# A change to a kernel

A Trainium2 kernel in raw Bass. Each change is traced through the code before it is run; then its result is given, and at the end why.

## The inputs

From the reference program:

~~~python
D_MODEL = 1024
BATCH = 1
SEQ = 512
DEPTH = 2
HEAD_DIM = 64
ROT_DIM = HEAD_DIM // 4
ROPE_THETA = 500000.0
NORM_EPS = 1e-6
Q_BLOCK = 128
D_FF = 2816
SB_HEADS = 4
NSA_HEADS = 8
NSA_GROUPS = 2
NSA_HPG = NSA_HEADS // NSA_GROUPS
NSA_CMP_LEN = 32
NSA_CMP_STRIDE = 16
NSA_CMP_HIDDEN = 2 * HEAD_DIM
NSA_SEL_LEN = 64
NSA_SEL_N = 16
NSA_WINDOW = 512
NSA_FORCED_SCORE = 1.0e4
DSA_HEADS = 4
DSA_IDX_HEADS = 8
DSA_IDX_DIM = 32
DSA_IDX_ROT = DSA_IDX_DIM // 4
DSA_TOPK = 256
SB_W = SB_HEADS * HEAD_DIM
NSA_QW = NSA_HEADS * HEAD_DIM
NSA_KVW = NSA_GROUPS * HEAD_DIM
DSA_QW = DSA_HEADS * HEAD_DIM
IN_WIDTHS = (SB_W, SB_W, SB_W,
             NSA_QW, NSA_KVW, NSA_KVW, NSA_KVW, NSA_KVW, NSA_KVW, NSA_KVW, 3 * NSA_HEADS,
             DSA_QW, HEAD_DIM, HEAD_DIM, DSA_IDX_HEADS * DSA_IDX_DIM, DSA_IDX_DIM, DSA_IDX_HEADS)
D_IN = sum(IN_WIDTHS)
DEPTH_2 = 1
HEADS_PER_GROUP = 8
DILATED_GROUPS = ((128, 1), (512, 4), (2048, 16))
N_GROUPS = len(DILATED_GROUPS)
def setup_inputs(seed=0):
    out = dict(first_inputs(seed))
    for name, value in second_inputs(seed + 1).items():
        if name != "x":
            out[name + "_2"] = value
    return out
def setup_inputs(seed=0):
    import zlib
    import numpy as np
    out = dict(_drawn_inputs(seed))
    spreads = {}
    factors = {'ffn1_norm': 2.922,
     'nsa_q_norm': 8.0,
     'nsa_k_norm': 8.0,
     'dsa_q_norm': 8.0,
     'dsa_k_norm': 8.0,
     'ffn2_norm': 4.012,
     'b_glu_2': 24.033,
     'b_conv_ln_2': 24.805,
     'rel_bias_table_2': 8.0,
     'g_pre_mix_2': 8.0,
     'b_dw_2': 31.689,
     'g_conv_ln_2': 8.0,
     'b_conv_out_2': 37.349,
     'g_post_mix_2': 8.0,
     'g_pre_ffn_2': 7.27,
     'g_post_ffn_2': 8.0}
    for name, (base, spread) in spreads.items():
        noise = np.random.default_rng([zlib.crc32(name.encode()), seed]).standard_normal(out[name].shape)
        drawn = base * np.exp(spread * noise) if base else spread * noise
        out[name] = jnp.asarray(drawn.astype(out[name].dtype))
    for name, factor in factors.items():
        out[name] = (out[name] * factor).astype(out[name].dtype)
    return out
~~~

## The kernel

This version passes the check below. Parts that the changes do not touch are left out, as marked.

~~~python
import math
from contextlib import ExitStack
import numpy as np
import concourse.bass as bass
from concourse import mybir
P = 128
F32 = mybir.dt.float32
F32R = mybir.dt.float32r
ALU = mybir.AluOpType
ACT = mybir.ActivationFunctionType
AX = mybir.AxisListType
D, S, L = 1024, 512, 2
KD = D // P
TB = S // P
DFF = 2816
FT = DFF // P
# ... lines 17 to 19 left out
UNIT = 8 * P
SLOTS = 4
AHEAD = 3
FFN_UNITS = 2 * FT + KD * 3
HD, G, SB_H = 64, 2, 4
STRIDE, NC = 16, 32
IDX_D = 32
GATE = 2 * HD
SMALL = GATE + 24 + 8
QS = HD ** -0.5
NG, NH2, CW = 3, 8, 31
CU = S + CW - 1
BW = 640
# ... lines 33 to 36 left out
class Place:
    def __init__(self, nc, start):
        self.nc, self.at, self.most = nc, start, start
    def tensor(self, name, cols, dtype=F32):
        t = self.nc.alloc_sbuf_tensor_at(name, [P, cols], dtype, offset=self.at)
        self.at += -(-cols * 4 // 32) * 32
        assert self.at <= 229368, (name, self.at)
        return t
def program(nc, A, out, layers=L, dumps=()):
    n_units = A["units"].shape[0]
    fixed = Place(nc, 16512)
    x = fixed.tensor("x", KD * S)
# ... lines 49 to 58 stand in the diff
    eps_col = fixed.tensor("eps_col", 2)
    val = [fixed.tensor(f"val{i}", S) for i in range(2)]
    sq = [fixed.tensor(f"sq{i}", S) for i in range(2)]
# ... lines 62 to 72 left out
    mix = Place(nc, arena)
    o_t = mix.tensor("o_t", KD * S)
    rs_full = mix.tensor("rstd_full", S)
    part3 = Place(nc, mix.at)
    o_hi = part3.tensor("o_hi", KD * S, F32R)
    o_lo = part3.tensor("o_lo", KD * S, F32R)
# ... lines 79 to 90 stand in the diff
    gn = part1.tensor("mixer_gains", A["mixer_gains"].shape[2])
    xc_hi = [part1.tensor(f"xc_hi{i}", S + STRIDE, F32R) for i in range(4)]
# ... lines 93 to 98 left out
    part2 = Place(nc, mix.at)
    sb_z = part2.tensor("sb_z", 1280)
    sb_a = part2.tensor("sb_a", 1280)
    relu, neg_s = val, sq
# ... lines 103 to 114 stand in the diff
    top8 = part2.tensor("top8", 8)
    neg_m = part2.tensor("neg_m", 80)
# ... lines 117 to 124 stand in the diff
    def pe_t(q):
        return gn[:, 1408 + q * STRIDE:1408 + (q + 1) * STRIDE]
# ... lines 127 to 160 left out
    neg_m3 = blk.tensor("neg_m3", 8)
    neg_m2, den2, rden2 = (blk.tensor(n, 32) for n in ("neg_m2", "den2", "rden2"))
# ... lines 163 to 168 stand in the diff
    def tile(t, k, n=S):
        return t[:, k * n:(k + 1) * n]
    bank = [nc.alloc_psum_tensor(f"bank{i}", [P, S], F32) for i in range(8)]
    o_bank = bank[5][:, 256:256 + HD]
    sem = nc.alloc_semaphore
    loaded, gains_loaded, consts_loaded = sem("x_loaded"), sem("gains_loaded"), sem("constants_loaded")
    raw_full = [sem(f"raw_full{s}") for s in range(SLOTS)]
    unit_hi, unit_lo, unit_used = sem("unit_hi_done"), sem("unit_lo_done"), sem("unit_used")
    arrived, released = sem("arrived"), sem("released")
    passed = sem("passed")
# ... lines 179 to 189 stand in the diff
    nums = [v.num for v in s.values()]
    assert nums == list(range(nums[0], nums[0] + len(nums)))
    phase_sems = range(nums[0], nums[-1] + 1)
    def fence(e, f):
        e.drain().then_inc(arrived, 1)
        if e is nc.gpsimd:
            e.wait_ge(arrived, 4 * f + 4)
            e.sem_inc(passed, 1)
            e.sem_clear(phase_sems)
            e.drain().then_inc(released, 1)
        e.wait_ge(released, f + 1)
# ... lines 201 to 208 stand in the diff
        nc.vector.tensor_tensor(w_lo[u % SLOTS][:], raw[u % SLOTS][:], w_hi[u % SLOTS][:].bitcast(F32),
                                ALU.subtract).then_inc(unit_lo, 1)
    def three(out_ap, w_h, w_l, r_h, r_l, first, last):
        nc.tensor.matmul(out_ap, w_h, r_h, start=first, stop=False)
        nc.tensor.matmul(out_ap, w_h, r_l, start=False, stop=False)
        return nc.tensor.matmul(out_ap, w_l, r_h, start=False, stop=last)
    def unit_product(pe, r, u, dst, hi, lo, k0=0, n=8, first=True, last=True, late=None):
        pe.wait_ge(unit_lo, SLOTS * r + u + 1)
        for k in range(n):
            w = slice(k * P, (k + 1) * P)
            if late is not None and k == n - 1:
                pe.wait_ge(late, n)
            mm = three(dst, w_hi[u % SLOTS][:, w], w_lo[u % SLOTS][:, w], tile(hi, k0 + k), tile(lo, k0 + k),
                       first and k == 0, last and k == n - 1)
        mm.then_inc(unit_used, 1)
# ... lines 224 to 257 left out
            nc.scalar.activation(tile(h_hi, k), val[k % 2][:], ACT.Copy).then_inc(s["h_hi"], 1)
# ... lines 259 to 271 left out
        nc.scalar.activation(hk, xk, ACT.Copy, scale=gain).then_inc(s["h_hi"], 1)
# ... lines 273 to 276 left out
    def ffn_pe(pe, f, r, post=False):
# ... lines 278 to 289 left out
        rd = r + FT // 2
# ... lines 291 to 310 left out
        rd = r + FT // 2
# ... lines 312 to 330 left out
        nc.vector.tensor_copy(rs_ffn[:], bank[6][:]).then_inc(s["rs_out"], 1)
# ... lines 332 to 341 left out
                        nc.vector.tensor_tensor(silu[t][:], bank[t][:], rs_ffn[:], ALU.mult).then_inc(s["gate"], 1)
# ... lines 343 to 345 left out
                nc.vector.tensor_tensor(val[t][:], silu[t][:], bank[2 + t][:], ALU.mult).then_inc(s["up"], 1)
# ... lines 347 to 352 left out
        rd = r + FT // 2
# ... lines 354 to 401 left out
    def mix1_pe(pe, f, r):
# ... lines 403 to 430 left out
        for u in range(24, 32):
            kv, part = (u - 24) // 4, (u - 24) % 4
            pe.wait_ge(unit_lo, SLOTS * r + u + 1)
            pe.sem_inc(passed, 1)
            for i in range(8):
                pos, q = 8 * (part % 2) + i, 2 * kv + part // 2
                w = slice(i * P, (i + 1) * P)
                for xs, ws in ((xc_hi, w_hi), (xc_lo, w_hi), (xc_hi, w_lo)):
                    for g in range(G):
                        half = slice(64 * g, 64 * g + 64)
# ... lines 441 to 464 left out
    def mix1_act(act, f, r, l):
# ... lines 466 to 471 left out
        for u in range(32):
            def out_t(c, b):
                act.wait_ge(s["turned"], 4 * c + b + 1)
                src = bank[chunk_banks(c)[b]][:, 0:512].rearrange("p (j t) -> p j t", j=4)
                dst = heads_t[:, 4 * c * S:4 * (c + 1) * S].rearrange("p (j t) -> p j t", j=4)[:, :, b * P:(b + 1) * P]
                for lo, hi, scale in {0: ((0, 4, QS),), 1: ((0, 2, 1.0), (2, 4, QS)), 2: ((0, 4, 1.0),)}[c]:
                    a = nc.scalar.activation(dst[:, lo:hi, :], src[:, lo:hi, :], ACT.Copy, scale=scale)
                a.then_inc(s["t_out"], 1)
            for c in range(3):
# ... lines 481 to 488 stand in the diff
                act.wait_ge(s["pad"], 1)
                nc.scalar.activation(xc_hi[q][:, 0:S], val[q % 2][:], ACT.Copy).then_inc(s["x_hi"], 1)
            if u == 9:
                act.wait_ge(s["stat_rs"], 1)
                act.wait_ge(unit_used, SLOTS * r + u + 1 + 1)
# ... lines 494 to 531 left out
        for h in range(4):
            rows = slice(32 * h, 32 * h + 32)
# ... lines 534 to 539 left out
    def mix1_dve(dve, f, r):
# ... lines 541 to 547 left out
        nc.vector.tensor_copy(rs_full[:], bank[6][:]).then_inc(s["rs_out"], 1)
# ... lines 549 to 569 left out
        def normalise(q, z, rows, n, gain, cos, sin):
# ... lines 571 to 575 left out
            link(nc.vector.tensor_tensor(zv, zv, hrs[rows, 0:n].unsqueeze(2).to_broadcast([p, n, HD]), ALU.mult))
            link(nc.vector.tensor_tensor(z[rows, 0:n * HD], z[rows, 0:n * HD], gain, ALU.mult))
# ... lines 578 to 585 stand in the diff
                    dve.wait_ge(s["mixer_in"], 32)
# ... lines 587 to 622 left out
        rows = slice(0, NC)
        squares(12, kcn, rows, 2)
        normalise(12, kcn, rows, 2, gn[0:NC, 1152:1280], cos_c[0:NC, :], sin_c[0:NC, :]).then_inc(s["roped"], 1)
    def scores_q(tile_i, half, b):
# ... lines 627 to 633 stand in the diff
            c = ORDER[j % 4]
# ... lines 635 to 655 stand in the diff
        return bank[n % 2]
    SLOT_COUNT = JOBS + 5
    def pieces(b, j):
        bt, k = divmod(j - 6, 4)
# ... lines 660 to 662 left out
        for kb in range(b + 3):
            if kb <= b:
                seq.append(("turn", bt, kb))
            if kb >= 2:
                seq.append(("values", bt, kb - 2))
# ... lines 668 to 680 stand in the diff
                i = Z_MADE.index(slot)
                if i == 0 and h > 0:
                    pe.wait_ge(s["sb_out"], h)
                elif i > 0:
                    pe.wait_ge(s["sb_zm"], 3 * h + i)
# ... lines 686 to 702 left out
            if slot == PV_SLOT:
                pe.wait_ge(s["sb_w"], h + 1)
                for j in range(TB):
                    n = S - j * P
                    mm = nc.tensor.matmul(bank[6][:, j * P:S], v_nat[:, j * 512 + (h // 2) * P:j * 512 + (h // 2 + 1) * P],
                                          sb_z[:, SB_OFF[j]:SB_OFF[j] + n], start=(j == 0), stop=(j == 3))
                mm.then_inc(s["sb_o"], 1)
# ... lines 710 to 716 stand in the diff
                    pe.wait_ge(s["idx_relu"], 8 * (b - 1) + h - 3)
                rows = slice(32 * (h % 4), 32 * (h % 4) + 32)
                nc.tensor.matmul(bank[IDX_BANK[h % 4]][:, 0:n], heads_t[rows, (9 + h // 4) * S + b * P:(9 + h // 4) * S + (b + 1) * P],
                                 heads_t[rows, 11 * S:11 * S + n], start=True, stop=True).then_inc(s["idx_mm"], 1)
# ... lines 721 to 736 stand in the diff
            for g in range(G):
                mm = nc.tensor.transpose(bank[7][:, g * P:(g + 1) * P], cmp_p[:, g * P:(g + 1) * P], ident)
# ... lines 739 to 760 stand in the diff
            pe.wait_ge(s["scaled_p"], BATCHES * b + bt + 1)
            if turns[0] >= 2:
                pe.wait_ge(s["pt_out"], turns[0] - 1)
            for c in range(4):
                mm = nc.tensor.transpose(bank[2 + turns[0] % 2][:, c * P:(c + 1) * P], prob[bt % 2][:, c * S + kb * P:c * S + (kb + 1) * P], ident)
            mm.then_inc(s["job_tr"], 1)
            turns[0] += 1
# ... lines 768 to 787 stand in the diff
                            compressed_turn(b)
                        turn(b, bt, kb)
                    elif kind == "values":
# ... lines 791 to 798 stand in the diff
            if slot == EXP_SLOT:
                act.wait_ge(s["sb_zm"], 3 * (h + 1))
                nc.scalar.activation(sb_a[:], sb_z[:], ACT.Abs).then_inc(s["sb_abs"], 1)
                act.wait_ge(s["sb_abs"], h + 1)
                nc.scalar.activation(sb_a[:], sb_a[:], ACT.Exp, scale=-1.0).then_inc(s["sb_e"], 1)
# ... lines 804 to 809 left out
            elif slot == OUT_SLOT:
                act.wait_ge(s["sb_o"], h + 1)
                rows = slice(64 * (h % 2), 64 * (h % 2) + 64)
                nc.scalar.activation(o_t[rows, (h // 2) * S:(h // 2 + 1) * S], bank[6][rows, :], ACT.Copy).then_inc(s["sb_out"], 1)
        def index_relu(b, heads):
            for h in heads:
                q = 8 * (b - 1) + h
                act.wait_ge(s["idx_mm"], q + 1)
                if q >= 2:
                    act.wait_ge(s["idx_acc"], q - 1)
                nc.scalar.activation(relu[q % 2][:, 0:(b + 1) * P], bank[IDX_BANK[h % 4]][:, 0:(b + 1) * P], ACT.Relu).then_inc(s["idx_relu"], 1)
        def scale_probs(b, bt):
            act.wait_ge(s["coef"], BATCHES * b + bt + 1)
            for c in range(3):
# ... lines 824 to 832 stand in the diff
            act.wait_ge(s["cmp_sub"], b + 1)
            nc.scalar.activation(cmp_p[:], cmp_s[:], ACT.Exp).then_inc(s["cmp_exp"], 1)
            w = (b + 1) * P
# ... lines 836 to 842 stand in the diff
                        act.wait_ge(s["job_tr"], turns_before(b, max(bt - 1, 0)))
                    nc.scalar.activation(prob[bt % 2][:, c * S:c * S + w], neg_s[n % 2][:, 0:w], ACT.Exp, scale=-1.0,
                                         bias=neg_m[:, m:m + 1], accum_out=den[:, m:m + 1]).then_inc(s["job_exp"], 1)
                if j >= 5 and j % 4 == 1 and j // 4 <= BATCHES:
                    scale_probs(b, j // 4 - 1)
                for kind, bt, kb in pieces(b, j):
                    if kind != "turn":
                        continue
                    if bt == 0 and kb == 0:
# ... lines 852 to 854 left out
                        nc.scalar.activation(cmp_t[:], bank[7][:, 0:256], ACT.Copy).then_inc(s["cmp_pt"], 1)
                    t = turns[0]
                    act.wait_ge(s["job_tr"], t + 1)
                    if t >= 2:
                        act.wait_ge(s["job_pv"], t - 1)
# ... lines 860 to 884 stand in the diff
            steps[0] += 1
            ins.then_inc(s["dve_step"], 1)
            dve.wait_ge(s["dve_step"], steps[0])
        sm = small[:].rearrange("p (b c) -> p b c", b=TB)
        def stick(h, slot):
            if slot in Z_READ:
# ... lines 891 to 894 left out
                for j in STICK_BLOCKS[i]:
                    at, n, src = SB_OFF[j], S - j * P, SB_OFF[j] - 512 * i
                    if n > P:
                        nc.vector.tensor_copy(sb_z[:, at + P:at + n], bank[6][:, src + P:src + n])
                    ins = nc.vector.tensor_tensor(sb_z[:, at:at + P], bank[6][:, src:src + P], mask_strict, ALU.add)
# ... lines 900 to 908 left out
                nc.vector.tensor_tensor(sb_z[:, at:at + n], sb_z[:, at:at + n], bank[6][:, 0:n], ALU.subtract).then_inc(s["sb_d"], 1)
        def index_sum(b, heads):
            for h in heads:
                q, n = 8 * (b - 1) + h, (b + 1) * P
                dve.wait_ge(s["idx_relu"], q + 1)
                if h > 0:
                    dve.wait_ge(s["idx_acc"], q)
# ... lines 916 to 928 stand in the diff
            for g in range(G):
                last = nc.vector.tensor_tensor(cs[:, 4 * g:4 * g + 4, :], bank[(2, 7)[g]][:, 0:P].rearrange("p (h c) -> p h c", h=4),
# ... lines 931 to 939 left out
            gate = sm[:, b, GATE:GATE + 24].rearrange("p (h k) -> p k h", k=3)
            link(nc.vector.tensor_tensor(cmp_m[:, 8:16], cmp_m[:, 8:16], gate[:, 0, :], ALU.mult))
            cp = cmp_p[:].rearrange("p (h c) -> p h c", h=8)
            nc.vector.tensor_tensor(cp, cp, cmp_m[:, 8:16].unsqueeze(2).to_broadcast([P, 8, NC]), ALU.mult).then_inc(s["cmp_scaled"], 1)
            def weights(bt):
                m = place(b, bt)
                dve.wait_ge(s["job_exp"], m + 4)
                ins = nc.vector.reciprocal(coef[:, m:m + 4], den[:, m:m + 4])
                if bt < 4:
                    link(ins)
                    gates = gate[:, 1 + bt // 2, :].rearrange("p (g h) -> p g h", g=G)[:, :, 2 * (bt % 2):2 * (bt % 2) + 2]
                    both4 = coef[:, m:m + 4].rearrange("p (g h) -> p g h", g=G)
                    ins = nc.vector.tensor_tensor(both4, both4, gates, ALU.mult)
# ... lines 953 to 959 stand in the diff
                if q >= 2:
                    dve.wait_ge(s["job_exp"], q - 1)
# ... lines 962 to 966 left out
                if b > 0 and j < 16:
                    src = index_s if j == 0 else picked
                    link(nc.vector.max(top8[:, 0:8], src[:, 0:n]))
                    link(nc.vector.match_replace(picked[:, 0:n], top8[:, 0:8], src[:, 0:n], -3e38))
                    if j == 15:
                        link(nc.vector.tensor_scalar(mask_k[:, 0:n], picked[:, 0:n], -2e38, NEG, ALU.is_gt, ALU.mult))
# ... lines 973 to 1014 stand in the diff
                act.wait_ge(s["x_new"], 4 * i + t + 3)
                act.wait_ge(s["ssq_add"], 4 * i + t + 1)
                a = bass.ds(4 * i * S + t * S, S)
                nc.scalar.activation(sq[t % 2][:], x[:, a], ACT.Square).then_inc(s["sq"], 1)
                scaled_hi(act, x[:, a], h_hi[:, a], gains[:, bass.ds(gn_col + 4 * i + t, 1)])
# ... lines 1020 to 1055 stand in the diff
                dve.wait_ge(unit_used, SLOTS * (rd + i) + t + 1 + 1)
                a = bass.ds(4 * i * S + t * S, S)
                nc.vector.tensor_tensor(x[:, a], x[:, a], bank[6 + t % 2][:], ALU.add).then_inc(s["x_new"], 1)
# ... lines 1059 to 1065 stand in the diff
        for g in range(NG):
            lhs = bias_tab[0:33, g * NH2:(g + 1) * NH2]
# ... lines 1068 to 1083 left out
    def bias_copies_pool(pool, l):
        n = NG * NH2 // L
        pool.wait_ge(bias_made, 16 * NG)
        rows = bias_once[bass.ds(n * l, n)].unsqueeze(1).to_broadcast([n, P, BW])
# ... lines 1088 to 1097 left out
    def blk1_pe(pe, f, r):
# ... lines 1099 to 1114 left out
        def sc(n):
# ... lines 1116 to 1122 left out
            for g, (_, w) in enumerate(spans(b)[0]):
                half, t, q0 = qk_tile(p, h, 2 * g)
                _, _, k0 = qk_tile(p, h, 2 * g + 1)
# ... lines 1126 to 1143 left out
        def pv(n):
# ... lines 1145 to 1148 left out
            parts = [(at + kb * P, g, b + 1 - w // P + kb) for g, (at, w) in enumerate(spans(b)[0]) for kb in range(w // P)]
# ... lines 1150 to 1235 left out
        at = [0]
# ... lines 1237 to 1290 left out
                nc.vector.tensor_reduce(neg_m2[:, n:n + 1], neg_m3[:, 0:3], AX.X, ALU.min).then_inc(s["job_red"], 1)
# ... lines 1292 to 1360 left out
            nc.scalar.activation(tile(o_hi2, t), bank[t % 2][:], ACT.Copy).then_inc(s["o_hi"], 1)
# ... lines 1362 to 1370 left out
        for u, tiles in enumerate(((0, 1, 2), (3, 4, 5), (6, 7))):
# ... lines 1372 to 1408 left out
        dve.sem_inc(s["m_val"], 2)
        dve.sem_inc(s["branches"], 1)
# ... lines 1411 to 1413 left out
            nc.vector.tensor_tensor(tile(o_lo2, t), bank[t % 2][:], tile(o_hi2, t).bitcast(F32), ALU.subtract).then_inc(s["o_lo"], 1)
# ... lines 1415 to 1444 left out
                nc.vector.tensor_tensor(val[t % 2][:], part2_[0][:], part2_[1][:], ALU.add).then_inc(s["m_val"], 1)
                dve.wait_ge(s["m_hi"], 4 * i + t + 1)
                nc.vector.tensor_tensor(m_lo2[:, a], val[t % 2][:], m_hi2[:, a].bitcast(F32), ALU.subtract).then_inc(s["m_lo"], 1)
# ... lines 1448 to 1477 left out
    with nc.Block() as block:
        @block.sync
        def _(sp):
            sp.dma_start(cst[:], A["constants"]).then_inc(consts_loaded, 16)
            sp.dma_start(gains[:], A["gains"]).then_inc(gains_loaded, 16)
            sp.dma_start(x[:], A["x"]).then_inc(loaded, 16)
            for q in range(SLOTS):
# ... lines 1485 to 1491 stand in the diff
                sp.dma_start(out[:, k * S:(k + 1) * S], tile(x, k)).then_inc(stored, 16)
            sp.wait_ge(stored, 16 * KD)
        @block.tensor
        def _(pe):
            pe.sem_inc(unit_used, 1)
            bias_rows_pe(pe)
            pe.wait_ge(consts_loaded, 16)
            with pe.Fori(0, L) as l:
# ... lines 1500 to 1507 stand in the diff
            ffn_pe(pe, F2 + 2, R2 + 22, post=True)
        @block.scalar
        def _(act):
# ... lines 1511 to 1518 left out
            for u in range(AHEAD):
                split_hi(act, 0, u)
            with act.Fori(0, L) as l:
# ... lines 1522 to 1529 stand in the diff
            ffn_act(act, F2 + 2, R2 + 22, last=True)
        @block.vector
        def _(dve):
# ... lines 1533 to 1539 left out
            for u in range(AHEAD):
                split_lo(dve, 0, u)
            with dve.Fori(0, L) as l:
# ... lines 1543 to 1550 stand in the diff
            ffn_dve(dve, F2 + 2, R2 + 22, last=True)
        @block.gpsimd
        def _(pool):
# ... lines 1554 to 1569 left out
def whole_units(w):
    return column_tiles(w).reshape(-1, P, UNIT)
def gate_up_units(w):
    return w.reshape(KD, P, 2, FT, P).transpose(3, 2, 1, 0, 4).reshape(2 * FT, P, UNIT)
def down_units(w):
    tiles = column_tiles(w)
# ... lines 1576 to 1588 left out
def mixer_units(a, l):
    w, parts, at = a["w_in"][l], {}, 0
# ... lines 1591 to 1593 left out
        parts[name] = w[:, at:at + width]
# ... lines 1595 to 1598 left out
    heads = np.concatenate([nq] + [parts[n] for n in ("nks", "nkw", "dq", "dk", "dk", "iq", "ik", "ik", "ik", "ik")], 1)
    small = np.concatenate([parts[n] for n in ("dv", "dv", "gate", "iw")], 1)
# ... lines 1601 to 1610 stand in the diff
    aw = NG * NH2 * HD
# ... lines 1612 to 1687 left out
~~~

## The check

Each version is built for the chip and then run in the instruction-level simulator with its race detector on. The run must end, and the outputs must be finite and agree with the reference within bounds. A version can fail by a data race, a semaphore race, a deadlock, NaN or inf, wrong values, a read of memory that it has not written, or a refusal by the build. The simulator fills memory that was never written with NaN and refuses most reads of bytes that still belong to an earlier tile.

## Change 1, to the kernel above

~~~diff
--- before.py
+++ after.py
@@ -49,10 +49,10 @@
     h_hi_at = fixed.at
     h_hi = fixed.tensor("h_hi", KD * S, F32R)
     h_lo = fixed.tensor("h_lo", KD * S, F32R)
+    raw_at = fixed.at
     raw = [fixed.tensor(f"unit_raw{s}", UNIT) for s in range(SLOTS)]
-    w_hi_at = fixed.at
     w_hi = [fixed.tensor(f"unit_hi{s}", UNIT, F32R) for s in range(SLOTS)]
-    w_lo = [fixed.tensor(f"unit_lo{s}", UNIT, F32R) for s in range(SLOTS)]
+    w_lo = [nc.alloc_sbuf_tensor_at(f"unit_lo{s}", [P, UNIT], F32R, offset=raw_at + s * UNIT * 4) for s in range(SLOTS)]
     cst = fixed.tensor("constants", A["constants"].shape[1])
     gains = fixed.tensor("gains", A["gains"].shape[1])
     tiny = fixed.tensor("norm_small", 8)
@@ -79,12 +79,10 @@
     m_hi = part3.tensor("m_hi", KD * S, F32R)
     m_lo = part3.tensor("m_lo", KD * S, F32R)
     mc = mix.tensor("mixer_constants", A["mixer_constants"].shape[1])
-    heads_at = mix.at
     heads_t = mix.tensor("heads_t", 12 * S)
     v_nat = mix.tensor("v_nat", TB * 512)
     small = mix.tensor("small", TB * SMALL)
     sb_t = mix.tensor("sb_t", 4 * S)
-    kc_at = mix.at
     kc_t = mix.tensor("kc_t", NC)
     vc_blk = mix.tensor("vc_blk", G * 256)
     part1 = Place(nc, mix.at)
@@ -103,12 +101,7 @@
     index_s, picked, mask_k = ssq, val[0], val[1]
     prob = [part2.tensor(f"prob{i}", 4 * S) for i in range(2)]
     prob_t = [part2.tensor(f"prob_t{i}", S) for i in range(2)]
-    idle = Place(nc, w_hi_at)
-    qk_hi = idle.tensor("qk_hi", 9 * S, F32R)
-    qk_lo = nc.alloc_sbuf_tensor_at("qk_lo", [P, 9 * S], F32R, offset=heads_at)
-    kc_lo = nc.alloc_sbuf_tensor_at("kc_lo", [P, NC], F32R, offset=kc_at)
-    kc_hi = idle.tensor("kc_hi", NC, F32R)
-    assert idle.at <= w_hi_at + 8 * UNIT * 4
+    gate_z = [part2.tensor(f"gate_z{i}", S) for i in range(2)]
     cmp_s, cmp_t = (part2.tensor(n, 256) for n in ("cmp_s", "cmp_t"))
     cmp_p = cmp_s
     cmp_m = part2.tensor("cmp_m", 16)
@@ -117,8 +110,8 @@
     den = part2.tensor("den", 80)
     coef = part2.tensor("coef", 80)
     zsq2 = relu
-    sig = [part3.tensor(f"sig{i}", S) for i in range(3)]
-    part = [silu_tile for silu_tile in (part3.tensor(f"part{i}", S) for i in range(3))]
+    sig = [part3.tensor(f"sig{i}", 3 * S) for i in range(2)]
+    part = [part3.tensor(f"part{i}", 3 * S) for i in range(2)]
     norm_heads = (8, 8, 2)
     def w2(kv):
         return gn[:, 1280 + kv * HD:1280 + (kv + 1) * HD]
@@ -163,6 +156,7 @@
     o_bank_cols = slice(256, 256 + HD)
     y_mix = nc.alloc_sbuf_tensor_at("y_mix", [P, KD * S], F32, offset=c_hi_at)
     bias_once = nc.dram_tensor("bias_once", (NG * NH2, BW), F32, kind="Internal").ap()
+    gate_dram = nc.dram_tensor("gate_rows", (3 * KD, P, S), F32, kind="Internal").ap()
     bias_dram = nc.dram_tensor("bias_rows", (NG * NH2, P * BW), F32, kind="Internal").ap()
     def bc(name, i):
         return b2[:, B2[name][0] + i:B2[name][0] + i + 1]
@@ -179,11 +173,13 @@
     stored, x_final = sem("stored"), sem("x_final")
     bias_made, bias_stored = sem("bias_made"), sem("bias_stored")
     bias_in = [sem(f"bias_in{i}") for i in range(2)]
+    gate_stored = [sem(f"gate_stored{i}") for i in range(2)]
+    gate_in = [sem(f"gate_in{i}") for i in range(2)]
     s = {}
     for n in ("gains_in bias_tab_in bias_mm bias_out_a bias_out_v glu qk_out o_out conv job_parts mean centred c_norm c_val c_hi c_lo ya_out x_post y_norm "
               "stat_sum stat_std stat_rs stat_diag rstd h_f32 h_hi h_lo "
               "dve_step x_val x_hi x_lo pad sb_out v_out t_out turned roped small_out hid cmp_mm cmp_turned mixer_in zn head_sum head_std gates vcb_zero "
-              "job_red job_sc job_exp job_tr job_pv pt_out gate up gate_free rs_out hid_n hid_tr split_hi split_lo coef scaled_a scaled_p cmp_scaled sb_z sb_sp sb_c sb_w sb_o sb_d sb_zm sb_abs sb_e sb_ln idx_mm idx_relu idx_acc "
+              "job_red job_sc job_exp job_tr job_pv pt_out gate up gate_free rs_out hid_n hid_tr coef scaled_a scaled_p cmp_scaled sb_z sb_sp sb_c sb_w sb_o sb_d sb_zm sb_abs sb_e sb_ln idx_mm idx_relu idx_acc "
               "cmp_sc cmp_exp cmp_tr cmp_pt cmp_o cmp_sub merged_o o_hi o_lo o_tr sig branches part_sum m_val m_hi m_lo "
               "silu prod act_hi act_lo x_new sq zeroed ssq_add").split():
         s[n] = sem(n)
@@ -201,8 +197,6 @@
         e.sem_inc(passed, 1)
     def split_hi(act, r, u):
         act.wait_ge(raw_full[u % SLOTS], 16 * (r + u // SLOTS + 1))
-        if not isinstance(r, int) or r * SLOTS + u >= SLOTS:
-            act.wait_ge(unit_used, SLOTS * r + u - (SLOTS - 1) + 1)
         nc.scalar.activation(w_hi[u % SLOTS][:], raw[u % SLOTS][:], ACT.Copy).then_inc(unit_hi, 1)
     def split_lo(dve, r, u):
         dve.wait_ge(unit_hi, SLOTS * r + u + 1)
@@ -481,8 +475,7 @@
                 for b, at in enumerate((16, 16, 17, 18)):
                     if u == at + 4 * c:
                         out_t(c, b)
-            if u + AHEAD < 32:
-                split_hi(act, r, u + AHEAD)
+            split_hi(act, r, u + AHEAD)
             if u in (1, 2, 3, 4):
                 q = u - 1
                 act.wait_ge(s["x_val"], q + 1)
@@ -578,8 +571,7 @@
             return rope(z[rows, 0:n * HD], rows, n, HD, 8, cos, sin)
         every = slice(0, P)
         for u in range(32):
-            if u + AHEAD < 32:
-                split_lo(dve, r, u + AHEAD)
+            split_lo(dve, r, u + AHEAD)
             if u in (1, 2, 3, 4):
                 q = u - 1
                 if q == 0:
@@ -627,7 +619,12 @@
         return heads_t[half, tile_i * S + b * P:tile_i * S + (b + 1) * P]
     JOBS, BATCHES = 20, 5
     ORDER = (0, 2, 1, 3)
-    O_BANK = (4, 5, 4, 5, 7)
+    GATE_BANK = 5
+    GATES = 3 * KD
+    def gate_fill(b, j):
+        if j < 20:
+            return [(6 * b + j // 4, 2 * (j % 4)), (6 * b + j // 4, 2 * (j % 4) + 1)]
+        return [(6 * b + 5, j - 20)]
     def job(b, j):
         n, bt = (b + 1) * P, j // 4
         if bt < 4:
@@ -635,21 +632,18 @@
             half, t = slice(64 * (c // 2), 64 * (c // 2) + 64), 2 * (bt % 2) + c % 2
             key = (4 + bt // 2) * S
         else:
-            c = j % 4
-            half, t = slice(64 * (c % 2), 64 * (c % 2) + 64), 6 + c // 2
+            c = ORDER[j % 4]
+            half, t = slice(64 * (c // 2), 64 * (c // 2) + 64), 6 + c % 2
             key = 8 * S
         query = slice(t * S + b * P, t * S + (b + 1) * P)
-        return bt, c, ((qk_hi[half, query], qk_lo[half, query]), (qk_hi[half, key:key + n], qk_lo[half, key:key + n]))
-    def batch_values(bt, kb):
+        return bt, c, heads_t[half, query], heads_t[half, key:key + n]
+    def batch_values(bt, kb, g):
         if bt < 4:
-            v0 = SB_H * HD + (bt // 2) * P
-            return v_nat[:, kb * 512 + v0:kb * 512 + v0 + P]
-        return small[:, kb * SMALL:kb * SMALL + P]
-    def to_split():
-        tiles = [slice(3 * i * S, 3 * (i + 1) * S) for i in range(3)]
-        pairs = [(qk_hi[:, c], heads_t[:, c], qk_lo[:, c]) for c in tiles]
-        return pairs[:2] + [(kc_hi[:], kc_t[:], kc_lo[:])] + pairs[2:]
-    PASSES = ((0, 0), (0, 1), (1, 0))
+            v0 = kb * 512 + SB_H * HD + (bt // 2) * P + g * HD
+            return v_nat[:, v0:v0 + HD]
+        return small[:, kb * SMALL:kb * SMALL + HD]
+    def batch_out(bt):
+        return (7, 0) if bt == 4 else (4, (bt % 2) * 2 * P)
     def place(b, bt, c=0):
         return JOBS * b + 4 * bt + c
     def score_bank(n):
@@ -668,13 +662,23 @@
         if bt < 2:
             seq.append(("cmp", bt, 0))
         return seq[3 * k:3 * k + 3] if k < 2 else seq[6:]
-    IDX_BANK = (2, 4, 5, 7)
+    IDX_BANK = (2, 3, 4, 7)
     SB_OFF = {0: 0, 1: 512, 3: 896, 2: 1024}
     STICK_BLOCKS = ((0,), (1, 3), (2,))
     Z_MADE, Z_READ, SUM_MADE, SUM_READ = (0, 2, 4), (2, 4, 6), (11, 13, 15), (13, 15, 17)
     EXP_SLOT, LN_SLOT, SP_SLOT, W_SLOT, PV_SLOT, OUT_SLOT = 7, 8, 10, 18, 20, 22
-    def mix2_pe(pe, f):
+    def mix2_pe(pe, f, r):
         fence(pe, f)
+        def gate(v, k):
+            if k == 0:
+                pe.wait_ge(unit_lo, SLOTS * r + v + 1)
+                if v > 0:
+                    pe.wait_ge(s["gate"], v)
+            w = slice(k * P, (k + 1) * P)
+            mm = three(bank[GATE_BANK][:], w_hi[v % SLOTS][:, w], w_lo[v % SLOTS][:, w], tile(h_hi, k), tile(h_lo, k),
+                       k == 0, k == KD - 1)
+            if k == KD - 1:
+                mm.then_inc(unit_used, 1)
         def stick(h, slot):
             half = slice(64 * (h % 2), 64 * (h % 2) + 64)
             if slot in Z_MADE:
@@ -710,7 +714,7 @@
         def index(b, heads):
             n = (b + 1) * P
             if 0 in heads:
-                pe.wait_ge(s["o_out"], 3 * b)
+                pe.wait_ge(s["o_out"], 2 * b)
                 pe.wait_ge(s["pt_out"], turns_before(b, 0))
             for h in heads:
                 if h >= 4:
@@ -721,16 +725,12 @@
         def compressed(b):
             if b > 0:
                 pe.wait_ge(s["idx_relu"], 8 * b)
-            if b == 0:
-                pe.wait_ge(s["split_lo"], 3)
-            keys = (kc_hi[:], kc_lo[:])
             for h in range(4):
                 query = slice(h * S + b * P, h * S + (b + 1) * P)
-                for p, (qp, kp) in enumerate(PASSES):
-                    for g in range(G):
-                        half = slice(64 * g, 64 * g + 64)
-                        mm = nc.tensor.matmul(bank[(2, 7)[g]][:, h * NC:(h + 1) * NC], (qk_hi, qk_lo)[qp][half, query], keys[kp][half, :],
-                                              start=(p == 0), stop=(p == 2))
+                for g in range(G):
+                    half = slice(64 * g, 64 * g + 64)
+                    mm = nc.tensor.matmul(bank[(2, 7)[g]][:, h * NC:(h + 1) * NC], heads_t[half, query], kc_t[half, :],
+                                          start=True, stop=True)
             mm.then_inc(s["cmp_sc"], 1)
         def compressed_turn(b):
             pe.wait_ge(s["cmp_scaled"], b + 1)
@@ -739,22 +739,19 @@
             mm.then_inc(s["cmp_tr"], 1)
         def compressed_values(b, bt):
             pe.wait_ge(s["cmp_pt"], b + 1)
-            probs = cmp_t[:].rearrange("p (g q) -> p g q", g=G)
+            bk, at = batch_out(bt)
             for i in range(2):
-                h = 2 * bt + i
-                dst = bank[O_BANK[bt]][:].rearrange("p (g i q) -> p g i q", g=G, i=2)[:, :, i, :]
-                mm = nc.tensor.matmul(dst, vc_blk[:, h * P:(h + 1) * P], probs, start=False, stop=False)
+                v0 = (2 * bt + i) * P
+                for g in range(G):
+                    mm = nc.tensor.matmul(bank[bk][64 * g:64 * g + 64, at + i * P:at + (i + 1) * P], vc_blk[:, v0 + g * HD:v0 + (g + 1) * HD],
+                                          cmp_t[:, g * P:(g + 1) * P], start=False, stop=False, skip_group_check=True)
             mm.then_inc(s["cmp_o"], 1)
         def scores(b, j):
             n = JOBS * b + j
             if n >= 2:
                 pe.wait_ge(s["job_red"], n - 1)
-            if n == 16:
-                pe.wait_ge(s["split_lo"], 4)
-            _, _, (q, k) = job(b, j)
-            for p, (qp, kp) in enumerate(PASSES):
-                mm = nc.tensor.matmul(score_bank(n)[:, 0:(b + 1) * P], q[qp], k[kp], start=(p == 0), stop=(p == 2))
-            mm.then_inc(s["job_sc"], 1)
+            _, _, q, k = job(b, j)
+            nc.tensor.matmul(score_bank(n)[:, 0:(b + 1) * P], q, k, start=True, stop=True).then_inc(s["job_sc"], 1)
         turns = [0]
         def turn(b, bt, kb):
             pe.wait_ge(s["scaled_a"], BATCHES * b + bt + 1)
@@ -768,20 +765,29 @@
         products = [0]
         def values(b, bt, kb):
             pe.wait_ge(s["pt_out"], products[0] + 1)
-            if kb == 0 and b > 0 and bt in (0, 1, 4):
-                pe.wait_ge(s["o_out"], 3 * b)
-            nc.tensor.matmul(bank[O_BANK[bt]][:], batch_values(bt, kb), prob_t[products[0] % 2][:],
-                             start=(kb == 0 and bt in (0, 1, 4)), stop=(kb == b and bt >= 2)).then_inc(s["job_pv"], 1)
+            if kb == 0 and b > 0 and bt in (0, 4):
+                pe.wait_ge(s["o_out"], 2 * b)
+            bk, at = batch_out(bt)
+            for g in range(G):
+                mm = nc.tensor.matmul(bank[bk][64 * g:64 * g + 64, at:at + 2 * P], batch_values(bt, kb, g),
+                                      prob_t[products[0] % 2][:, 2 * g * P:2 * (g + 1) * P], start=(kb == 0 and bt in (0, 4)),
+                                      stop=(kb == b and bt >= 3), skip_group_check=True)
+            mm.then_inc(s["job_pv"], 1)
             products[0] += 1
         for b in range(TB):
             if b > 0:
-                index(b, range(8))
+                index(b, range(4))
+                for k in (5, 6, 7):
+                    gate(6 * b - 1, k)
+                index(b, range(4, 8))
             compressed(b)
             scores(b, 0)
             scores(b, 1)
             for j in range(SLOT_COUNT):
                 if j + 2 < JOBS:
                     scores(b, j + 2)
+                fill = gate_fill(b, j)
+                gate(*fill[0])
                 for kind, bt, kb in pieces(b, j):
                     if kind == "turn":
                         if bt == 0 and kb == 0:
@@ -791,8 +797,12 @@
                         values(b, bt, kb)
                     else:
                         compressed_values(b, bt)
+                for chunk in fill[1:]:
+                    gate(*chunk)
                 stick(b, j)
-    def mix2_act(act, f):
+        for k in (5, 6, 7):
+            gate(GATES - 1, k)
+    def mix2_act(act, f, r):
         fence(act, f)
         turns = [0]
         def stick(h, slot):
@@ -824,9 +834,6 @@
                 head = prob[bt % 2][:, c * S:c * S + (b + 1) * P]
                 a = nc.scalar.activation(head, head, ACT.Copy, scale=coef[:, place(b, bt, c):place(b, bt, c) + 1])
             a.then_inc(s["scaled_a"], 1)
-        pairs = to_split()
-        for hi, v, _ in pairs:
-            nc.scalar.activation(hi, v, ACT.Copy).then_inc(s["split_hi"], 1)
         for b in range(TB):
             if b > 0:
                 index_relu(b, range(8))
@@ -836,7 +843,7 @@
             for j in range(SLOT_COUNT):
                 n = JOBS * b + j
                 if j < JOBS:
-                    bt, c, _ = job(b, j)
+                    bt, c, _, _ = job(b, j)
                     m = place(b, bt, c)
                     act.wait_ge(s["job_red"], n + 1)
                     if j % 4 == 0 and (b > 0 or bt >= 2):
@@ -860,25 +867,35 @@
                     nc.scalar.activation(prob_t[t % 2][:], bank[2 + t % 2][:], ACT.Copy).then_inc(s["pt_out"], 1)
                     turns[0] += 1
                 stick(b, j)
+                if j in SPLIT_SLOTS:
+                    split_hi(act, r, 6 * b + SPLIT_SLOTS.index(j) + AHEAD)
             act.wait_ge(s["job_pv"], turns[0])
-            for i, (bk, tile0) in enumerate(((4, 2), (5, 4), (7, 6))):
-                for g in range(2):
-                    rows = slice(64 * g, 64 * g + 64)
-                    dst = o_t[rows, tile0 * S:(tile0 + 2) * S].rearrange("p (i t) -> p i t", i=2)[:, :, b * P:(b + 1) * P]
-                    src = bank[bk][rows, 2 * g * P:2 * (g + 1) * P].rearrange("p (i t) -> p i t", i=2)
-                    a = nc.scalar.activation(dst, src, ACT.Copy)
-                a.then_inc(s["o_out"], 1)
+            for bk, tile0, n in ((4, 2, 4), (7, 6, 2)):
+                dst = o_t[:, tile0 * S:(tile0 + n) * S].rearrange("p (i t) -> p i t", i=n)[:, :, b * P:(b + 1) * P]
+                nc.scalar.activation(dst, bank[bk][:, 0:n * P].rearrange("p (i t) -> p i t", i=n), ACT.Copy).then_inc(s["o_out"], 1)
     def turns_before(b, bt):
         return BATCHES * b * (b + 1) // 2 + bt * (b + 1)
+    SPLIT_SLOTS = (2, 6, 10, 14, 18, 22)
     def mix2_pool(pool, f, l):
         fence(pool, f)
         bias_copies_pool(pool, l)
+        def store_gate(v):
+            pool.wait_ge(s["gate"], v + 1)
+            pool.dma_start(gate_dram[v], gate_z[v % 2][:]).then_inc(gate_stored[v % 2], 16)
         for b in range(TB):
+            if b > 0:
+                store_gate(6 * b - 1)
             for bt in range(BATCHES):
+                if bt > 0:
+                    store_gate(6 * b + bt - 1)
                 pool.wait_ge(s["coef"], BATCHES * b + bt + 1)
                 tile3 = prob[bt % 2][:, 3 * S:3 * S + (b + 1) * P]
                 nc.gpsimd.tensor_scalar(tile3, tile3, coef[:, place(b, bt, 3):place(b, bt, 4)], None, ALU.mult).then_inc(s["scaled_p"], 1)
-    def mix2_dve(dve, f):
+            store_gate(6 * b + 4)
+        store_gate(GATES - 1)
+        for i in range(2):
+            pool.wait_ge(gate_stored[i], 8 * GATES * l + 8 * GATES)
+    def mix2_dve(dve, f, r, l):
         fence(dve, f)
         steps = [0]
         def link(ins):
@@ -916,13 +933,16 @@
                 prev = index_s[:, 0:n] if h else mask_c[:, 512 - n:512]
                 nc.vector.scalar_tensor_tensor(out=index_s[:, 0:n], in0=relu[q % 2][:, 0:n], scalar=sm[:, b, GATE + 24 + h:GATE + 25 + h],
                                                in1=prev, op0=ALU.mult, op1=ALU.add).then_inc(s["idx_acc"], 1)
-        for i, (hi, v, lo) in enumerate(to_split()):
-            dve.wait_ge(s["split_hi"], i + 1)
-            nc.vector.tensor_tensor(lo, v, hi.bitcast(F32), ALU.subtract).then_inc(s["split_lo"], 1)
+        def gate_out(v):
+            dve.wait_ge(unit_used, SLOTS * r + v + 1 + 1)
+            if v >= 2:
+                dve.wait_ge(gate_stored[v % 2], 8 * GATES * l + 16 * (v // 2))
+            nc.vector.tensor_tensor(gate_z[v % 2][:], bank[GATE_BANK][:], rs_full[:], ALU.mult).then_inc(s["gate"], 1)
         for b in range(TB):
             n = (b + 1) * P
             if b > 0:
                 index_sum(b, range(8))
+                gate_out(6 * b - 1)
                 dve.wait_ge(s["idx_acc"], 8 * b)
             dve.wait_ge(s["cmp_sc"], b + 1)
             cs = cmp_s[:].rearrange("p (h c) -> p h c", h=8)
@@ -953,7 +973,7 @@
                 ins.then_inc(s["coef"], 1)
             def reduce(j):
                 q = JOBS * b + j
-                bt, c, _ = job(b, j)
+                bt, c, _, _ = job(b, j)
                 m = place(b, bt, c)
                 mask = mask_c[:, 512 - n:512] if j < 16 or b == 0 else mask_k[:, 0:n]
                 dve.wait_ge(s["job_sc"], q + 1)
@@ -973,42 +993,46 @@
             for j in range(JOBS):
                 reduce(j)
                 stick(b, j)
+                if j % 4 == 3:
+                    split_lo(dve, r, 6 * b + j // 4 + AHEAD)
+                    gate_out(6 * b + j // 4)
             weights(BATCHES - 1)
+            split_lo(dve, r, 6 * b + 5 + AHEAD)
+        gate_out(GATES - 1)
     def mix3_pe(pe, f, r):
         fence(pe, f)
-        with pe.Fori(0, KD) as m:
-            for g in range(3):
-                pe.wait_ge(s["gate_free"], 3 * m + g + 1)
-                unit_product(pe, r + m, g, bank[g][:], h_hi, h_lo)
-            pe.wait_ge(s["branches"], m + 1)
-            pe.wait_ge(s["o_lo"], KD)
-            pe.wait_ge(unit_lo, SLOTS * (r + m) + 3 + 1)
+        for m in range(KD):
+            if m >= 2:
+                pe.wait_ge(s["branches"], m - 1)
+            if m == 0:
+                pe.wait_ge(s["o_lo"], KD)
+            pe.wait_ge(unit_lo, SLOTS * r + m + 1)
             for k in range(KD):
                 br = 0 if k < 2 else 1 if k < 6 else 2
                 w = slice(k * P, (k + 1) * P)
-                mm = three(bank[3 + br][:], w_hi[3][:, w], w_lo[3][:, w], tile(o_hi, k), tile(o_lo, k), k in (0, 2, 6), k in (1, 5, 7))
+                mm = three(bank[3 * (m % 2) + br][:], w_hi[m % SLOTS][:, w], w_lo[m % SLOTS][:, w], tile(o_hi, k), tile(o_lo, k),
+                           k in (0, 2, 6), k in (1, 5, 7))
             mm.then_inc(unit_used, 1)
         pe.wait_ge(s["m_lo"], KD - 1)
-        rd = r + KD
+        rd = r + KD // SLOTS
         with pe.Fori(0, 2) as i:
             for t in range(4):
                 pe.wait_ge(s["x_new"], 4 * i + t + 1)
                 unit_product(pe, rd + i, t, bank[6 + t % 2][:], m_hi, m_lo, late=s["m_lo"])
-    def mix3_act(act, f, r, gn_col):
+    def mix3_act(act, f, r, gn_col, l):
         fence(act, f)
-        for u in range(AHEAD):
-            split_hi(act, r, u)
         for t in range(KD):
             nc.scalar.activation(tile(o_hi, t), tile(o_t, t), ACT.Copy).then_inc(s["o_hi"], 1)
-        with act.Fori(0, KD) as m:
-            for g in range(3):
-                split_hi(act, r + m, g + AHEAD)
-                act.wait_ge(s["gate"], 3 * m + g + 1)
-                nc.scalar.activation(sig[g][:], sig[g][:], ACT.Sigmoid).then_inc(s["sig"], 1)
-            split_hi(act, r + m, 3 + AHEAD)
-            act.wait_ge(s["m_val"], m + 1)
-            nc.scalar.activation(m_hi[:, bass.ds(m * S, S)], val[0][:], ACT.Copy).then_inc(s["m_hi"], 1)
-        rd = r + KD
+        for m in range(KD):
+            split_hi(act, r, m + AHEAD)
+            act.wait_ge(gate_in[m % 2], 8 * KD * l + 16 * (m // 2 + 1))
+            nc.scalar.activation(sig[m % 2][:], sig[m % 2][:], ACT.Sigmoid).then_inc(s["sig"], 1)
+            if m > 0:
+                act.wait_ge(s["m_val"], m)
+                nc.scalar.activation(tile(m_hi, m - 1), val[(m - 1) % 2][:], ACT.Copy).then_inc(s["m_hi"], 1)
+        act.wait_ge(s["m_val"], KD)
+        nc.scalar.activation(tile(m_hi, KD - 1), val[(KD - 1) % 2][:], ACT.Copy).then_inc(s["m_hi"], 1)
+        rd = r + KD // SLOTS
         with act.Fori(0, 2) as i:
             for t in range(4):
                 split_hi(act, rd + i, t + AHEAD)
@@ -1020,36 +1044,28 @@
     def mix3_dve(dve, f, r, gn_col):
         fence(dve, f)
         dve.sem_inc(s["x_new"], 2)
-        dve.sem_inc(s["gate_free"], 3)
-        dve.sem_inc(s["branches"], 1)
-        for u in range(AHEAD):
-            split_lo(dve, r, u)
         for t in range(KD):
             dve.wait_ge(s["o_hi"], t + 1)
             nc.vector.tensor_tensor(tile(o_lo, t), tile(o_t, t), tile(o_hi, t).bitcast(F32), ALU.subtract).then_inc(s["o_lo"], 1)
-        with dve.Fori(0, KD) as m:
-            for g in range(4):
-                split_lo(dve, r + m, g + AHEAD)
-                if g < 3:
-                    dve.wait_ge(unit_used, SLOTS * (r + m) + g + 1 + 1)
-                    dve.wait_ge(s["branches"], m + 1)
-                    ins = nc.vector.tensor_tensor(sig[g][:], bank[g][:], rs_full[:], ALU.mult)
-                    ins.then_inc(s["gate"], 1)
-                    dve.wait_ge(s["gate"], 3 * m + g + 1)
-                    dve.sem_inc(s["gate_free"], 1)
-            dve.wait_ge(unit_used, SLOTS * (r + m) + 4 + 1)
-            dve.wait_ge(s["sig"], 3 * m + 3)
-            nc.vector.tensor_tensor(part[0][:], sig[0][:], bank[3][:], ALU.mult)
-            nc.vector.tensor_tensor(part[1][:], sig[1][:], bank[4][:], ALU.mult)
-            nc.vector.tensor_tensor(part[2][:], sig[2][:], bank[5][:], ALU.mult).then_inc(s["branches"], 1)
-            dve.wait_ge(s["branches"], m + 2)
-            nc.vector.tensor_tensor(part[0][:], part[0][:], part[1][:], ALU.add).then_inc(s["part_sum"], 1)
-            dve.wait_ge(s["part_sum"], m + 1)
-            nc.vector.tensor_tensor(val[0][:], part[0][:], part[2][:], ALU.add).then_inc(s["m_val"], 1)
+        def low(m):
             dve.wait_ge(s["m_hi"], m + 1)
-            a = bass.ds(m * S, S)
-            nc.vector.tensor_tensor(m_lo[:, a], val[0][:], m_hi[:, a].bitcast(F32), ALU.subtract).then_inc(s["m_lo"], 1)
-        rd = r + KD
+            nc.vector.tensor_tensor(tile(m_lo, m), val[m % 2][:], tile(m_hi, m).bitcast(F32), ALU.subtract).then_inc(s["m_lo"], 1)
+        for m in range(KD):
+            split_lo(dve, r, m + AHEAD)
+            if m >= 2:
+                low(m - 2)
+                dve.wait_ge(s["m_val"], m - 1)
+            dve.wait_ge(s["sig"], m + 1)
+            dve.wait_ge(unit_used, SLOTS * r + m + 1 + 1)
+            parts, gates = part[m % 2], sig[m % 2]
+            for br in range(3):
+                ins = nc.vector.tensor_tensor(tile(parts, br), tile(gates, br), bank[3 * (m % 2) + br][:], ALU.mult)
+            ins.then_inc(s["branches"], 1)
+            dve.wait_ge(s["branches"], m + 1)
+            nc.vector.tensor_tensor(tile(parts, 0), tile(parts, 0), tile(parts, 1), ALU.add).then_inc(s["part_sum"], 1)
+        low(KD - 2)
+        low(KD - 1)
+        rd = r + KD // SLOTS
         with dve.Fori(0, 2) as i:
             for t in range(4):
                 split_lo(dve, rd + i, t + AHEAD)
@@ -1059,7 +1075,22 @@
                 scaled_lo(dve, x[:, a], h_hi[:, a], h_lo[:, a], gains[:, bass.ds(gn_col + 4 * i + t, 1)], 4 * i + t + 1)
     def mix3_pool(pool, f):
         fence(pool, f)
+        def load_gates(m):
+            if m >= 2:
+                pool.wait_ge(s["branches"], m - 1)
+            src = gate_dram[3 * m:3 * m + 3].rearrange("g p t -> p g t")
+            pool.dma_start(sig[m % 2][:].rearrange("p (g t) -> p g t", g=3), src).then_inc(gate_in[m % 2], 16)
+        load_gates(0)
+        load_gates(1)
         nc.gpsimd.memset(ssq[:], 0.0).then_inc(s["ssq_add"], 2)
+        for m in range(KD):
+            pool.wait_ge(s["part_sum"], m + 1)
+            if m >= 2:
+                pool.wait_ge(s["m_lo"], m - 1)
+            parts = part[m % 2]
+            nc.gpsimd.tensor_tensor(val[m % 2][:], tile(parts, 0), tile(parts, 2), ALU.add).then_inc(s["m_val"], 1)
+            if m + 2 < KD:
+                load_gates(m + 2)
         sum_squares(pool)
     def bias_rows_pe(pe):
         pe.wait_ge(s["bias_tab_in"], 32)
@@ -1485,7 +1516,7 @@
                 sp.dma_start(raw[q][:], A["units"][q]).then_inc(raw_full[q], 16)
             with sp.Fori(1, n_units // SLOTS) as r:
                 for q in range(SLOTS):
-                    sp.wait_ge(unit_lo, SLOTS * r + q - (SLOTS - 1))
+                    sp.wait_ge(unit_used, SLOTS * r + q - (SLOTS - 1) + 1)
                     sp.dma_start(raw[q][:], A["units"][SLOTS * r + q]).then_inc(raw_full[q], 16)
             for k in range(KD):
                 sp.wait_ge(x_final, k + 1)
@@ -1500,8 +1531,8 @@
                 r, f = l * PER_LAYER, l * PHASES
                 ffn_pe(pe, f, r)
                 mix1_pe(pe, f + 1, r + 17)
-                mix2_pe(pe, f + 2)
-                mix3_pe(pe, f + 3, r + 25)
+                mix2_pe(pe, f + 2, r + 25)
+                mix3_pe(pe, f + 3, r + 31)
                 ffn_pe(pe, f + 4, r + 35)
             blk1_pe(pe, F2, R2)
             blk2_pe(pe, F2 + 1, R2 + 13)
@@ -1522,8 +1553,8 @@
                 r, f = l * PER_LAYER, l * PHASES
                 ffn_act(act, f, r, 3 * KD * l + KD)
                 mix1_act(act, f + 1, r + 17, l)
-                mix2_act(act, f + 2)
-                mix3_act(act, f + 3, r + 25, 3 * KD * l + 2 * KD)
+                mix2_act(act, f + 2, r + 25)
+                mix3_act(act, f + 3, r + 31, 3 * KD * l + 2 * KD, l)
                 ffn_act(act, f + 4, r + 35, 3 * KD * l + 3 * KD)
             blk1_act(act, F2, R2)
             blk2_act(act, F2 + 1, R2 + 13)
@@ -1543,8 +1574,8 @@
                 r, f = l * PER_LAYER, l * PHASES
                 ffn_dve(dve, f, r, 3 * KD * l + KD)
                 mix1_dve(dve, f + 1, r + 17)
-                mix2_dve(dve, f + 2)
-                mix3_dve(dve, f + 3, r + 25, 3 * KD * l + 2 * KD)
+                mix2_dve(dve, f + 2, r + 25, l)
+                mix3_dve(dve, f + 3, r + 31, 3 * KD * l + 2 * KD)
                 ffn_dve(dve, f + 4, r + 35, 3 * KD * l + 3 * KD)
             blk1_dve(dve, F2, R2)
             blk2_dve(dve, F2 + 1, R2 + 13)
@@ -1601,10 +1632,9 @@
     w1 = a["nsa_cmp_w1"][l].reshape(2, 4, 8, HD, P).transpose(0, 1, 3, 2, 4).reshape(8, HD, UNIT)
     gates = whole_units(a["w_gate"][l]).reshape(3, KD, P, UNIT)
     heads_b = a["w_br_b"][l].reshape(2, 4, HD, D).transpose(1, 0, 2, 3).reshape(512, D)
-    heads_c = a["w_br_c"][l].reshape(2, 2, HD, D).transpose(1, 0, 2, 3).reshape(256, D)
-    branches = whole_units(np.concatenate([a["w_br_a"][l], heads_b, heads_c], 0))[None]
+    branches = whole_units(np.concatenate([a["w_br_a"][l], heads_b, a["w_br_c"][l]], 0))
     return [whole_units(turned), natural_units(values), natural_units(heads), small_units(small),
-            np.concatenate([w1, w1], 1), np.concatenate([gates, branches]).transpose(1, 0, 2, 3).reshape(4 * KD, P, UNIT),
+            np.concatenate([w1, w1], 1), gates.transpose(1, 0, 2, 3).reshape(3 * KD, P, UNIT), branches,
             whole_units(a["w_out"][l])]
 def block2_units(a):
     w = a["w_in_2"][0]
~~~

### Trace

**1. Hunks in order.**
- `w_lo` moves onto `raw`'s bytes; `w_hi_at`, `heads_at`, `kc_at` go.
- `qk_hi/qk_lo/kc_hi/kc_lo` go; `gate_z` joins part2. `sig` and `part` become two buffers of 3*S.
- New DRAM `gate_dram`; semaphores `gate_stored`, `gate_in`; `split_hi/split_lo` semaphores go.
- `split_hi` loses its `unit_used` wait; SP waits `unit_used` instead of `unit_lo`.
- mix1 splits to unit 34.
- mix2: fp32 score operands, `batch_out` (banks 4 and 7), `IDX_BANK` 5 to 3, gate products in bank 5, stores by Pool.
- mix3: gates loaded, banks 0-5 alternate, the last add moves to Pool.
- Rounds: mix2 r+25, mix3 r+31; weights reordered, `w_br_c` natural.

**2. Are the weight slots safe with `w_lo` over `raw`?** For unit u, SP waits `SLOTS * r + q - (SLOTS - 1) + 1` = u-2. `unit_used` starts at 1, so unit u-4 finished gives (u-4)+1+1 = u-2. The DMA therefore follows PE's last read of `w_hi` and `w_lo` in that slot. `split_hi` waits `raw_full`, which carries that order to the `w_hi` write, so the deleted wait is implied. `split_lo` writes each element onto the fp32 element it reads, with the same pattern; it waits `unit_hi`, so ScalarE has read `raw` already. Closed.

**3. Unit counts.** mix1 has 32 units, rounds 17 to 25; mix2 has 24, to 31; mix3 has 8 + 8, rounds 31 to 35. mix1 leaves units 32-34 split, which are mix2's 0-2. mix2 splits `6*b + i + 3`: 3 to 26, and 24-26 are mix3's 0-2. mix3 goes on from 3 to 10, then `rd = r + 2` splits 11 to 18. No gap or repeat. In `mixer_units`, gates come out as 3m+g, branches as eight column tiles, in the order consumed.

**4. Does mix1's longer split block?** ScalarE at u=31 splits unit 34, needing unit 30 used: the same lag as at earlier u. Whether PE at units 28-30 needs later DVE or ScalarE iterations lies in omitted lines; the printed turns end at u=26.

**5. Gate schedule on PE.** `gate_fill(0, 0)` gives v=0, chunks 0 and 1; j=3 gives 6 and 7. j=20..24 gives v=6b+5, chunks 0..4; 5, 6, 7 come inside the next index, or after the last loop for v=23. Every unit gets eight chunks, `start` at k=0. `pe.wait_ge(s["gate"], v)` means products 0..v-1 have been read out of bank 5. `O_BANK` and the old index use of bank 5 are gone; no other printed mix2 line touches it.

**6. Can PE, ScalarE, DVE and SP wait in a ring?** DVE slot 3 of b: `reduce(3)`, then `split_lo(6b+3)`, which needs ScalarE slot 2. That split needs unit 6b-1 used, done in PE's index section. `gate_out(6b)` needs PE slot 3, whose `scores(5)` needs `reduce(3)`, already issued. At slot 7, `split_lo(6b+4)` needs ScalarE slot 6, hence unit 6b, PE slot 3. `gate_out(6b+1)` needs PE slot 7, whose `scores(9)` needs `reduce(7)`, ahead of the wait; the pieces up to it need coefficients of batch 0 and at most `pt_out` from ScalarE slot 6, which needs `reduce(6)`. Where `weights(0)` is called is omitted; slot 5's `scale_probs` needs it. Slot 22's split of 6b+8 needs unit 6b+4, PE slot 19; DVE asks only after `weights(4)`, which slot 21 needs. No ring.

**7. Pool stores.** For v=2 DVE waits `16 * (v // 2)` = 16, the store of v=0. Pool issues that after scaling batch 0, whose coefficients come well before slot 11. Per layer each parity gets 12 stores, 192 = `8 * GATES`. `store_gate(6b-1)` precedes batch 0; `gate_out(6b-1)` follows `index_sum`, after PE's chunks 5-7. One store per semaphore is outstanding, so no increment is ambiguous. Pool waits both totals before the fence, ordering the DRAM reads and freeing `gate_z`.

**8. PSUM bits in bank 4.** `start=(kb == 0 and bt in (0, 4))`. For bt=0, g=0 clears quadrants 0-1 and g=1 quadrants 2-3, each across the 2 KiB bank; the Trainium skill, "PSUM — Partial Sum Buffer", states this zero region. Batch 1 at columns 256-511 then overwrites clear bits; batches 2 and 3 add to 0 and 1. Compressed products come after the batch's values in `seq`. For b=0: turn 0, values 0, cmp. Index bits from bank 4 are cleared by the next bt=0.

**9. Bank reuse.** `o_out` now counts 2 per block, and index and first values wait `2 * b`. Bank 3 for index: PE waits `pt_out` at `turns_before(b, 0)`, so earlier turns are copied; `compressed` waits `idx_relu` 8b before later turns. Row-half matmuls: index heads sit in four banks; compressed halves use 2 and 7. In jobs, `ORDER` alternates c//2 with n%2, so halves keep different banks. The two column halves of bank 4's values occupy different quadrants with full row height.

**10. Head order.** DSA c reads tile 6 + c%2, half c//2: head 2(c%2)+c//2. It lands in rows 64(c//2), tile 6+c%2, which is natural order for `w_br_c`. For NSA, column block (bt%2)*2+i goes to tile 2+2(bt%2)+i, as before. Compressed: `vc_blk` columns v0+g*64 with `cmp_t` of group g pick the blocks the old copy kept.

**11. mix3 trips.** m=0: PE fills banks 0-2, m=1 banks 3-5, m=2 waits `branches` 1. DVE m=2 does `low(0)`, needing `m_hi` 1, from ScalarE m=1, needing `m_val` 1, from Pool after `part_sum` 1. DVE then waits `m_val` 1 before rewriting `part[0]`. Pool m=2 waits `m_lo` 1 before `val[0]`. `load_gates(2)` waits `branches` 1, after products from `sig[0]`. m=7: Pool waits `m_lo` 6 = `low(5)`, at DVE's m=7 start; `low(6)`, `low(7)` follow and reach KD for `late`. `gate_in` grows 64 = `8 * KD` per layer and parity. Pool operands are SBUF only.

**12. Initial credits.** mix3 drops `gate_free` and the `branches` credit together with their uses; PE and Pool count from zero. `x_new` 2 and `ssq_add` 2 stay.

**13. Space.** `fixed` shrinks by 16 KiB; part3 grows 12 KiB and part2 4 KiB. Nothing grows past the old top. `h_hi`, `h_lo` and `rs_full` already lived until mix3, so the gates may read them in mix2.

**14. Weighing.** Nothing printed fails. The riskiest new access is the DMA into `raw`, now also `w_lo`, closed by SP's `unit_used` wait; next is bank 4 sharing, closed by the batch 0 start. Left over are hidden mix1 waits and `skip_group_check`. The forecast is a pass.

Verdict before the run: it passes the check (chance of passing: 80 in 100).

### Result

The version passed the check.

## Why change 1 passed

A near version failed with a semaphore race:

~~~text
SemaphoreRace: DVE (I-11255) waits for semaphore $166 gate_st >= 16, which can be met by Pool (I-14338) (incremented it to 16) and also by Pool (I-14342) (incremented it to 32): on hardware the wait may pass after either.
~~~

From that version to this one (the hunks that bear on the fault; one other is left out):

~~~diff
--- before.py
+++ after.py
@@ -174,9 +174,11 @@
     bias_made, bias_stored = sem("bias_made"), sem("bias_stored")
     bias_in = [sem(f"bias_in{i}") for i in range(2)]
+    gate_stored = [sem(f"gate_stored{i}") for i in range(2)]
+    gate_in = [sem(f"gate_in{i}") for i in range(2)]
     s = {}
     for n in ("gains_in bias_tab_in bias_mm bias_out_a bias_out_v glu qk_out o_out conv job_parts mean centred c_norm c_val c_hi c_lo ya_out x_post y_norm "
               "stat_sum stat_std stat_rs stat_diag rstd h_f32 h_hi h_lo "
               "dve_step x_val x_hi x_lo pad sb_out v_out t_out turned roped small_out hid cmp_mm cmp_turned mixer_in zn head_sum head_std gates vcb_zero "
-              "gate_st gate_in job_red job_sc job_exp job_tr job_pv pt_out gate up gate_free rs_out hid_n hid_tr coef scaled_a scaled_p cmp_scaled sb_z sb_sp sb_c sb_w sb_o sb_d sb_zm sb_abs sb_e sb_ln idx_mm idx_relu idx_acc "
+              "job_red job_sc job_exp job_tr job_pv pt_out gate up gate_free rs_out hid_n hid_tr coef scaled_a scaled_p cmp_scaled sb_z sb_sp sb_c sb_w sb_o sb_d sb_zm sb_abs sb_e sb_ln idx_mm idx_relu idx_acc "
               "cmp_sc cmp_exp cmp_tr cmp_pt cmp_o cmp_sub merged_o o_hi o_lo o_tr sig branches part_sum m_val m_hi m_lo "
               "silu prod act_hi act_lo x_new sq zeroed ssq_add").split():
@@ -880,5 +882,5 @@
         def store_gate(v):
             pool.wait_ge(s["gate"], v + 1)
-            pool.dma_start(gate_dram[v], gate_z[v % 2][:]).then_inc(s["gate_st"], 16)
+            pool.dma_start(gate_dram[v], gate_z[v % 2][:]).then_inc(gate_stored[v % 2], 16)
         for b in range(TB):
             if b > 0:
@@ -892,6 +894,7 @@
             store_gate(6 * b + 4)
         store_gate(GATES - 1)
-        pool.wait_ge(s["gate_st"], 16 * GATES)
-    def mix2_dve(dve, f, r):
+        for i in range(2):
+            pool.wait_ge(gate_stored[i], 8 * GATES * l + 8 * GATES)
+    def mix2_dve(dve, f, r, l):
         fence(dve, f)
         steps = [0]
@@ -934,5 +937,5 @@
             dve.wait_ge(unit_used, SLOTS * r + v + 1 + 1)
             if v >= 2:
-                dve.wait_ge(s["gate_st"], 16 * (v - 1))
+                dve.wait_ge(gate_stored[v % 2], 8 * GATES * l + 16 * (v // 2))
             nc.vector.tensor_tensor(gate_z[v % 2][:], bank[GATE_BANK][:], rs_full[:], ALU.mult).then_inc(s["gate"], 1)
         for b in range(TB):
@@ -1017,5 +1020,5 @@
                 pe.wait_ge(s["x_new"], 4 * i + t + 1)
                 unit_product(pe, rd + i, t, bank[6 + t % 2][:], m_hi, m_lo, late=s["m_lo"])
-    def mix3_act(act, f, r, gn_col):
+    def mix3_act(act, f, r, gn_col, l):
         fence(act, f)
         for t in range(KD):
@@ -1023,5 +1026,5 @@
         for m in range(KD):
             split_hi(act, r, m + AHEAD)
-            act.wait_ge(s["gate_in"], 16 * (m + 1))
+            act.wait_ge(gate_in[m % 2], 8 * KD * l + 16 * (m // 2 + 1))
             nc.scalar.activation(sig[m % 2][:], sig[m % 2][:], ACT.Sigmoid).then_inc(s["sig"], 1)
             if m > 0:
@@ -1077,5 +1080,5 @@
                 pool.wait_ge(s["branches"], m - 1)
             src = gate_dram[3 * m:3 * m + 3].rearrange("g p t -> p g t")
-            pool.dma_start(sig[m % 2][:].rearrange("p (g t) -> p g t", g=3), src).then_inc(s["gate_in"], 16)
+            pool.dma_start(sig[m % 2][:].rearrange("p (g t) -> p g t", g=3), src).then_inc(gate_in[m % 2], 16)
         load_gates(0)
         load_gates(1)
@@ -1552,5 +1555,5 @@
                 mix1_act(act, f + 1, r + 17, l)
                 mix2_act(act, f + 2, r + 25)
-                mix3_act(act, f + 3, r + 31, 3 * KD * l + 2 * KD)
+                mix3_act(act, f + 3, r + 31, 3 * KD * l + 2 * KD, l)
                 ffn_act(act, f + 4, r + 35, 3 * KD * l + 3 * KD)
             blk1_act(act, F2, R2)
@@ -1572,5 +1575,5 @@
                 ffn_dve(dve, f, r, 3 * KD * l + KD)
                 mix1_dve(dve, f + 1, r + 17)
-                mix2_dve(dve, f + 2, r + 25)
+                mix2_dve(dve, f + 2, r + 25, l)
                 mix3_dve(dve, f + 3, r + 31, 3 * KD * l + 2 * KD)
                 ffn_dve(dve, f + 4, r + 35, 3 * KD * l + 3 * KD)
~~~

The easiest break was the reuse of the two `gate_z` buffers, whose stores Pool issues while DVE overwrites them. DVE guards each overwrite with `dve.wait_ge(gate_stored[v % 2], 8 * GATES * l + 16 * (v // 2))`, and Pool counts the stores by parity with `.then_inc(gate_stored[v % 2], 16)`. Store v is issued only after `s["gate"]` reaches v+1, and DVE produces gate v only after store v-2 has landed, so each parity semaphore has one store in flight.

The near version counted all stores on `s["gate_st"]` and waited `16 * (v - 1)`. At v=2 that is 16, meant for store 0, but store 1 may already be in flight on the same semaphore. The message says exactly this: the wait for `gate_st >= 16` can be met by Pool (I-14338) or by Pool (I-14342); likely these are stores 0 and 1. The rule comes from the message and from the DMA page, which asks for one semaphore per in-flight slot.

The new semaphores stand outside `s`, so the fence does not clear them; hence the `l` terms: 12 stores of 16 give 192 = `8 * GATES` a layer. `gate_in` is split likewise, 4 loads of 16 giving 64 = `8 * KD`; its old race is not run.

The trace in hindsight. The forecast was right. Step 7 decided it: "One store per semaphore is outstanding, so no increment is ambiguous", with 12 stores and 192 per layer and parity, which recounts correctly. Step 11's 64 for `gate_in` is also right, though it did not say why the loads need two semaphores.

Step 9's "Row-half matmuls: index heads sit in four banks; compressed halves use 2 and 7" is wrong only in its label: `index` takes 32-row quarters, by `rows = slice(32 * (h % 4), 32 * (h % 4) + 32)`. The heads do sit in four banks, and heads 4 to 7 return to them with the same rows as heads 0 to 3, so its conclusion holds.

Steps 4 and 6 rested partly on left-out lines, the mix1 waits and the call of `weights`; the pass settles both for the simulator. It settles nothing about bank sharing on the chip.

To carry over. When DMAs fill or drain two alternating buffers, and one may be in flight during a wait that counts only the other, check that each buffer's DMAs count on their own semaphore and, if that semaphore survives the layer loop uncleared, that every wait adds the exact total of earlier layers.
